# A change to a kernel

A Trainium2 kernel in raw Bass. Each change is traced through the code before it is run; then its result is given, and at the end why.

## The inputs

From the reference program:

~~~python
D_MODEL = 1024
BATCH = 1
SEQ = 256
DEPTH = 2
DEC_BATCH = 8
DEC_SEQ = 8
PAST_LEN = 256
PAGE_SIZE = 128
N_EVEN = (DEPTH + 1) // 2
N_ODD = DEPTH // 2
H_A = 8
HD_A = 64
ROT_DIM = HD_A // 4
ROPE_THETA = 500000.0
MOBA_BLOCK = 256
MOBA_TOPK = 3
Q_CHUNK = 64
H_R = 8
DK_R = 64
DV_R = 128
RET_CHUNK = 128
S5_GROUP = 16
S5_GROUPS = D_MODEL // S5_GROUP
S5_STATE = 64
MOE_GROUPS = 4
MOE_PER_GROUP = 8
N_EXPERTS = MOE_GROUPS * MOE_PER_GROUP
MOE_TOPK = 2
D_EXPERT = D_MODEL // 2
MOE_BLOCK = 128
A_W = H_A * HD_A
R_QK = H_R * DK_R
R_V = H_R * DV_R
IN_EVEN = 3 * A_W + 2 * R_QK + 2 * R_V
MIX_EVEN = A_W + R_V
SPLIT_EVEN = (A_W, 2 * A_W, 3 * A_W, 3 * A_W + R_QK, 3 * A_W + 2 * R_QK, 3 * A_W + 2 * R_QK + R_V)
NEG_INF = -1e30
EPS = 1e-6
kernel_name = 'hybrid_moba_retention_s5_hmoe_step'
~~~

The reference program's inputs, by name, type and shape:

~~~text
x_prompt: float32 [1, 256, 1024]
x_sample: float32 [8, 8, 1024]
cache_k: float32 [1, 20, 128, 8, 64]
cache_v: float32 [1, 20, 128, 8, 64]
state_ret: float32 [1, 8, 8, 64, 128]
state_s5_re: float32 [1, 8, 64, 64]
state_s5_im: float32 [1, 8, 64, 64]
page_table: int32 [8, 2]
norm1: float32 [2, 1024]
norm2: float32 [2, 1024]
norm_f: float32 [1024]
w_in_even: float32 [1, 1024, 4608]
w_out_even: float32 [1, 1536, 1024]
s5_lam_re: float32 [1, 64, 64]
s5_lam_im: float32 [1, 64, 64]
s5_log_dt: float32 [1, 64]
s5_b_re: float32 [1, 64, 64, 16]
s5_b_im: float32 [1, 64, 64, 16]
s5_c_re: float32 [1, 64, 16, 64]
s5_c_im: float32 [1, 64, 16, 64]
s5_d: float32 [1, 1024]
s5_w_glu: float32 [1, 1024, 2048]
s5_b_glu: float32 [1, 2048]
moe_w_group: float32 [2, 1024, 4]
moe_b_group: float32 [2, 4]
moe_w_expert: float32 [2, 1024, 32]
moe_b_expert: float32 [2, 32]
moe_w13: float32 [2, 32, 1024, 1024]
moe_w2: float32 [2, 32, 512, 1024]
~~~

## The kernel

This version passes the check below. Parts that the changes do not touch are left out, as marked.

~~~python
from contextlib import ExitStack, contextmanager
import concourse.bass as bass
import numpy as np
from concourse import mybir
F32 = mybir.dt.float32
I32 = mybir.dt.int32
U32 = mybir.dt.uint32
ALU = mybir.AluOpType
ACT = mybir.ActivationFunctionType
X = mybir.AxisListType.X
P = 128
D = 1024
KC = D // P
TILES = 3
ROWS = (128, 128, 64)
NTOK = sum(ROWS)
NSEQ, DSEQ = 8, 8
NS = NSEQ * DSEQ
H, HD = 8, 64
ROT = 8
DK, DV = 64, 128
PAGE = 128
IN_W = 4608
MIX_W = 1536
KM = MIX_W // P
# ... lines 26 to 43 left out
STRIP = [slice(32 * q, 32 * q + 32) for q in range(STRIPS)]
HI = slice(64, 128)
UNITS = 3
RING = 9
# ... lines 48 to 53 left out
def constants():
# ... lines 55 to 86 left out
    seq = (np.arange(NS)[:, None] // DSEQ == np.arange(NSEQ)[None]).astype(f)
# ... lines 88 to 93 left out
    n, kk = np.arange(NSEQ)[None, :, None], np.arange(NS)[None, None]
    own = np.where((kk // DSEQ == n) & (kk % DSEQ <= t), 0, NEG).astype(f)
    out["own"] = own.reshape(NS, NSEQ // 2, 2, NS).transpose(2, 0, 1, 3).reshape(P, NSEQ // 2, NS)
# ... lines 97 to 103 left out
    place = np.zeros((P, 2, 2, 32), f)
    for p in range(P):
        g2, c = divmod(p % 32, C5)
        for s2 in range(2):
            place[p, g2, s2, C5 * s2 + c] = 1
    out["place"] = place.reshape(P, P)
    tok = np.arange(P, dtype=f)[:, None] + 128 * np.arange(TILES, dtype=f)[None]
    out["token"] = tok.astype(f)
    out["heads"] = np.broadcast_to((np.arange(P)[:, None] % 32 // DSEQ == np.arange(4)[None])[:, :, None],
# ... lines 113 to 116 left out
        self.eng, self.sem, self.n = eng, sem, 0
# ... lines 118 to 125 left out
class Core:
# ... lines 127 to 129 left out
        self.nest, self.ctx, self.dirty = [], [], []
    def lasting_semaphores(self, ctx):
        def sem(name):
            return ctx.enter_context(self.nc.semaphore(name))
        self.w5_raw = [sem(f"w5_raw{b}") for b in range(2)]
        self.w5_out = [sem("w5_" + n) for n in ("fs_out", "cs_out", "a8_out")]
        self.ring_ready = [[sem(f"ring_ready{li}{r}") for r in range(RING)] for li in range(2)]
    @contextmanager
    def phase(self):
        self.nest.append([])
        with ExitStack() as ctx:
            self.ctx.append(ctx)
            yield ctx
# ... lines 143 to 161 left out
    def sem(self, name):
        s = self.ctx[-1].enter_context(self.nc.semaphore(name))
        assert s.num not in self.dirty, "too few clean semaphores"
        self.nest[-1].append(s.num)
        return s
    def sb(self, ctx, name, shape, dt=F32):
        return ctx.enter_context(self.nc.sbuf_tensor(name, shape, dt))
    def ps(self, ctx, name, shape):
        return ctx.enter_context(self.nc.psum_tensor(name, shape, F32))
def norm_phase(k, tag, gain, chunks, store, ahead=None, later=None, behind=None, gain_at=None):
    nc = k.nc
    with k.phase() as ctx:
        xn = later[0] if later else k.sb(ctx, f"xn_{tag}", [P, TILES, D])
        g = gain_at if gain_at is not None else k.sb(ctx, f"gain_{tag}", [P, D])
        ss = k.sb(ctx, f"ss_{tag}", [P, 4])
# ... lines 177 to 180 left out
        own, inv, root = k.sem(f"own_{tag}"), k.sem(f"inv_{tag}"), k.sem(f"root_{tag}")
# ... lines 182 to 187 left out
        with nc.Block() as block:
            @block.sync
            def _(sp):
# ... lines 191 to 196 left out
                if ahead:
                    ahead(sp)
# ... lines 199 to 201 left out
                if behind:
                    behind(sp)
# ... lines 204 to 206 left out
            def _(act):
                act.wait_ge(cleared, 1)
                nc.scalar.activation(rstd[:], ss[:], ACT.Sqrt).then_inc(warm, 1)
                act.wait_ge(warm, 1)
                for t in range(TILES):
# ... lines 212 to 214 left out
                    nc.scalar.activation(xn[0:r, t, :], k.h[0:r, t, :], ACT.Square,
                                         accum_out=ss[0:r, t:t + 1]).then_inc(squares, 1)
                act.wait_ge(inv, 1)
                nc.scalar.activation(rstd[:], ms[:], ACT.Sqrt).then_inc(root, 1)
# ... lines 219 to 225 left out
            def _(dve):
                nc.vector.memset(ss[:], 1.0).then_inc(cleared, 1)
# ... lines 228 to 232 left out
                o.do(nc.vector.tensor_scalar(ss[:], ss[:], 1.0 / D, EPS, ALU.mult, ALU.add))
                nc.vector.reciprocal(ms[:], ss[:]).then_inc(inv, 1)
                dve.wait_ge(root, 1)
# ... lines 236 to 259 left out
class S5Weights:
    def __init__(self, k, ctx, mix, spare):
        self.k = k
        def sb(name, shape, dt=F32):
            return k.sb(ctx, "w5_" + name, shape, dt)
# ... lines 265 to 270 left out
        self.t0, self.t1, self.fs = (mix[:, i, 512:MIX_W] for i in range(3))
# ... lines 272 to 280 left out
        S, v = self.k.nc.scalar, self.values()
# ... lines 282 to 287 left out
    def vector(self, dve):
# ... lines 289 to 293 left out
        lo, hi = slice(0, 64), slice(64, 128)
# ... lines 295 to 320 left out
        own.do(V.tensor_scalar(v["kf"], v["kf"], -big, None, ALU.add))
        st("a1", "kf", -6.28125, "ang")
# ... lines 323 to 328 stand in the diff
        ar, ai, wr, wi = self.ar, self.ai, self.wr, self.wi
        own.inc(V.memset(ar[:, 0], 1.0))
# ... lines 331 to 357 left out
        for half in range(2):
            j = slice(4 * half, 4 * half + 4)
# ... lines 360 to 367 left out
        own.do(V.tensor_copy(self.a8[:, 1], ai[:, CH]))
        own.inc(V.tensor_scalar(wi[lo], wi[lo], -1.0, None, ALU.mult))
# ... lines 370 to 375 stand in the diff
        G, own, raw = self.k.nc.gpsimd, self.own, self.raw[n % 2]
        g = slice(GL * n, GL * (n + 1))
# ... lines 378 to 413 left out
def in_proj_phases(k, z, gain, mix, qt, load_later, spare):
# ... lines 415 to 418 left out
    with k.phase() as ctx:
        def sb(name, shape, dt=F32):
            return k.sb(ctx, name, shape, dt)
# ... lines 422 to 429 left out
        tables = k.sem("turn_tables")
        weights = S5Weights(k, ctx, mix, spare)
        gcol, ss, ms = sb("gain_col", [P, KC]), sb("ss_in", [P, 4]), sb("ms_in", [P, 4])
# ... lines 433 to 444 left out
        S = {n: k.sem("at_" + n) for n in "roped pool own qt_turned qt_copied scores scaled probs p_turned p_copied pv mixed".split()}
# ... lines 446 to 469 left out
        with nc.Block() as block:
            @block.sync
            def _(sp):
# ... lines 473 to 476 left out
                weights.load(sp)
                for r in range(1, SLOTS_IN):
                    sp.dma_start(wr[:, r], w[:, :, r * NB:(r + 1) * NB]).then_inc(w_ready[r], 16)
                for t, name in ((rope, "rope"), (xpos, "xpos"), (causal, "causal")):
                    sp.dma_start(t[:], k.c[name]).then_inc(tables, 16)
# ... lines 482 to 495 left out
            def _(pool):
                own = Own(pool, S["pool"])
                pool.wait_ge(w_ready[0], 16)
                weights.gpsimd_first(pool)
                pool.wait_ge(tables, 48)
# ... lines 501 to 513 left out
                weights.gpsimd_rest(pool)
            @block.tensor
            def _(pe):
# ... lines 517 to 569 left out
                def step(slot):
                    if slot == slots[0]:
                        pe.wait_ge(ident_in, 16)
                    if slot in plan:
                        take[plan[slot][0]](*plan[slot][1:])
                    if slot in turns_r:
                        turn_r(turns_r[slot])
                for n in range(BLOCKS):
# ... lines 578 to 580 left out
                    for t in range(2):
# ... lines 582 to 596 left out
                        step((n, t))
                    if n % 2:
# ... lines 599 to 605 left out
                        step((n, 2))
            @block.scalar
            def _(act):
                def turn_qk(t):
                    act.wait_ge(S["qt_turned"], t + 1)
                    for g in range(2):
                        nc.scalar.copy(qt[:, 4 * g:4 * g + 4, P * t:P * t + ROWS[t]],
                                       ps[:, g].rearrange("p (c n) -> p c n", c=4)[:, :, 0:ROWS[t]]).then_inc(S["qt_copied"], 1)
                def scores(u):
# ... lines 615 to 618 left out
                    nc.scalar.activation(pr[:, :, 0:P * (t + 1)], sc[:, :, 0:P * (t + 1)], ACT.Exp).then_inc(S["probs"], 1)
# ... lines 620 to 624 left out
                def turn_r(m):
                    t, g = m // 2, m % 2
                    act.wait_ge(S["p_turned"], order[m])
                    nc.scalar.copy(qt[:, 8 + 4 * g:12 + 4 * g, P * t:P * t + ROWS[t]],
# ... lines 629 to 631 left out
                nc.scalar.activation(rstd[:, 3:4], ss[:, 3:4], ACT.Sqrt)
# ... lines 633 to 641 left out
                for t in range(TILES):
                    act.wait_ge(h_in[t], 16)
                    nc.scalar.activation(aside[t][0:ROWS[t]], k.h[0:ROWS[t], t, :], ACT.Square,
                                         accum_out=ss[0:ROWS[t], t:t + 1]).then_inc(squares, 1)
                act.wait_ge(inverted, 1)
                nc.scalar.activation(rstd[:, 0:3], ms[:, 0:3], ACT.Sqrt).then_inc(rooted, 1)
                act.wait_ge(rooted, 1)
                for n in range(BLOCKS):
# ... lines 650 to 653 left out
                    if n == 0:
                        weights.scalar(act)
                    for t in range(TILES):
                        step = plan.get((n, t))
                        if step and step[0] in take:
                            take[step[0]](*step[1:])
# ... lines 660 to 662 left out
            def _(dve):
# ... lines 664 to 683 left out
                def values(u):
                    t, hg = units[u]
                    dve.wait_ge(S["pv"], u + 1)
                    V.tensor_tensor(mix[:, t, hg * 256:(hg + 1) * 256].rearrange("p (j b d) -> p j b d", b=2, d=HD),
# ... lines 688 to 690 left out
                def rotate(t, n, ps, scale):
                    r, at = ROWS[t], n * NB
                    def heads(a):
# ... lines 694 to 696 left out
                    for part, lo, hi in pieces:
                        n_h = (hi - lo) // DK
                        co, si = (heads(xpos[0:r, t, i, part]).broadcast_to([r, n_h, DK // 2, 2]) for i in range(2))
                        x, y = heads(ps[:, lo:hi]), heads(rb[0:r, lo:hi])
# ... lines 701 to 711 left out
                def step(slot):
                    if slot in plan and plan[slot][0] in take:
                        take[plan[slot][0]](*plan[slot][1:])
                V.memset(ss[:], 1.0).then_inc(blank, 1)
                dve.wait_ge(x_in, 16)
# ... lines 717 to 722 stand in the diff
                dve.wait_ge(rooted, 1)
# ... lines 724 to 730 stand in the diff
                    if turned:
                        dve.wait_ge(done[0], n + 1)
                        rotate(0, n, zp[:, 0, n % 2, 0:NB], rstd[:, 0:1])
                        dve.sem_inc(rotated, 1)
                    step((n, 0))
# ... lines 736 to 739 left out
                    else:
                        V.tensor_scalar(z[:, 1, n * NB:(n + 1) * NB], zp[:, 1, n % 2, 0:NB], rstd[:, 1:2], None, ALU.mult
# ... lines 742 to 747 stand in the diff
                            if m in ROTATED:
                                rotate(2, m, zs[rows, 0:NB], rstd[rows, 2:3])
                                dve.sem_inc(copied[2], 1)
# ... lines 751 to 757 stand in the diff
    tables = {name: k.sb(ctx, "mixer_" + name, shape) for name, shape in places.items()}
    ready = k.sem("mixer_tables")
    def load(sp):
        for name, t in tables.items():
            sp.dma_start(t[:], k.c[name]).then_inc(ready, 16)
    return tables, ready, load
def even_mixer_phase(k, z, mix, qt, tables, tables_ready, spare):
    nc, c = k.nc, k.c
    PAIRS = NSEQ // 2
    with k.phase() as ctx:
        def sb(name, shape, dt=F32):
            return k.sb(ctx, name, shape, dt)
        dmat, dmat_s, dq, dk, dk_s, dc, own_mask = (tables[n] for n in "dmat dmat_s dq dk dk_s dc own".split())
        heads = tables["heads"][:].rearrange("p h d -> p (h d)")
# ... lines 772 to 780 left out
        ss = sb("ss_state", [P, NSEQ, 4, DV])
        tmp = sb("tmp_o", [P, H * DV])
        nrm, nrm2 = sb("nrm", [P, TILES, H]), sb("nrm2", [P, TILES, H])
        qb = sb("qb", [P, NSEQ, 320])
# ... lines 785 to 793 left out
        scs, prs = sb("scs", [P, 2, 320]), sb("prs", [P, 2, 320])
        prst = spare[:, 0:768].rearrange("p (a b n) -> p a b n", a=2, b=3)
# ... lines 796 to 801 stand in the diff
        po = k.ps(ctx, "mix_po", [P, 2, 512])
        pd = k.ps(ctx, "mix_pd", [P, 2, 512])
        S = {n: k.sem("mx_" + n) for n in (
            "pages states own x_back "
            "blank decayed_s ss_new "
            "att decayed ocross orr kd state st_copied st_final st_stored kvm qm "
            "qb s_scores s_scaled s_probs ps_turned ps_copied s_pv s_out s_stored s_loaded "
            "s_masked o_ready squares osq root osil gated squared zeroed ss_stored actown").split()}
        kv_ready = [k.sem(f"mx_kv_ready{m}") for m in range(PAIRS)]
        flat_state = "h d e -> (h d) e"
        with nc.Block() as block:
            @block.sync
            def _(sp):
                sp.dma_start(pages[:], k.i["page_table"].rearrange("(a n) p -> a (n p)", a=1)).then_inc(S["pages"], 16)
                sp.dma_start(ss[:], k.i["state_ret"][0].rearrange("n h d e -> n (h d) e")
                             .rearrange("n (c p) e -> p n c e", p=P)).then_inc(S["states"], 16)
                sp.wait_ge(S["pages"], 16)
                def attention_leaves(i, m):
                    sp.wait_ge(S["s_out"], i + 1)
                    sp.dma_start(k.d["smix"][m], so[:, m]).then_inc(S["s_stored"], 16)
                    sp.wait_ge(S["s_stored"], 16 * (i + 1))
                    for j in range(2):
                        n = 2 * m + j
                        sp.dma_start(mix[DSEQ * n:DSEQ * (n + 1), 2, 0:512].rearrange("t (h e) -> t h e", h=H),
                                     k.d["smix"][m, NS * j:NS * (j + 1)].rearrange("(h t) e -> t h e", t=DSEQ)
                                     ).then_inc(S["s_loaded"], 16)
                for m in PAIR_ORDER:
                    if m == 2:
                        sp.wait_ge(S["kd"], 2)
                        sp.wait_ge(S["kvm"], NSEQ)
                    elif m == 1:
# ... lines 833 to 837 left out
                            sp.dma_start(whole[2 * n + g], k.i["cache_kv"][bass.ds(page, 1)].rearrange("a p f -> p (a f)")
                                         ).then_inc(kv_ready[m], 16)
# ... lines 840 to 852 stand in the diff
                pool.wait_ge(tables_ready, 16 * 8)
                for t in range(2):
# ... lines 855 to 857 left out
                nc.gpsimd.memset(qb[:], 0.0).then_inc(S["zeroed"], 1)
                nc.gpsimd.memset(big[:], 0.0).then_inc(S["zeroed"], 1)
                for n in range(NSEQ):
# ... lines 861 to 863 left out
                for t in range(TILES):
# ... lines 865 to 867 left out
                    nc.gpsimd.tensor_tensor(mix[0:r, t, 512:MIX_W], mix[0:r, t, 512:MIX_W], z[0:r, t, GR:], ALU.mult
                                            ).then_inc(S["gated"], 1)
            @block.tensor
            def _(pe):
                def q_of(base, h, lo, n):
                    b = 64 * (h % 2)
                    return qt[b:b + 64, base + h // 2, lo:lo + n]
                for t in range(TILES):
# ... lines 876 to 898 left out
                    if t == 2:
                        pe.wait_ge(S["qm"], 1)
                        pe.wait_ge(S["states"], 16)
                        for h, n in [(4 * i + j, n) for i in range(2) for n in range(NSEQ) for j in range(4)]:
# ... lines 903 to 905 left out
                            last = nc.tensor.matmul(pd[at:at + NS, h % 2, (h // 4) * DV:(h // 4 + 1) * DV],
                                                    big[b:b + 64, lo:lo + 64], ss[b:b + 64, n, h // 2, :],
                                                    start=n == 0, stop=n == NSEQ - 1)
# ... lines 909 to 915 left out
                def state(n):
                    if n >= 2:
                        pe.wait_ge(S["ss_new"], n - 1)
# ... lines 919 to 923 left out
                def pair_scores(i):
                    m = PAIR_ORDER[i]
                    pe.wait_ge(kv_ready[m], 64)
                    if i >= 2:
                        pe.wait_ge(S["s_scaled"], i - 1)
                    for b in range(3):
                        for turn in range(2):
                            for strip in range(STRIPS):
                                j, half = divmod(strip, 2)
                                ch = 2 * half + turn
                                rhs = kv(2 * m + j, b, 0)[:, ch * P:(ch + 1) * P] if b < 2 else qt[:, 4 + ch, 256:320]
                                last = nc.tensor.matmul(ps[STRIP[strip], i % 2, b * P:b * P + (P, P, NS)[b]],
                                                        qb[:, 2 * m + j, ch * 64 + 32 * half:ch * 64 + 32 * half + 32], rhs,
                                                        start=turn == 0, stop=turn == 1)
                    last.then_inc(S["s_scores"], 1)
                def turn_probs(i):
                    pe.wait_ge(S["s_probs"], i + 1)
                    if i >= 2:
                        pe.wait_ge(S["ps_copied"], i - 1)
# ... lines 943 to 945 left out
                    last.then_inc(S["ps_turned"], 1)
                def values(i):
                    m = PAIR_ORDER[i]
                    pe.wait_ge(S["ps_copied"], i + 1)
# ... lines 950 to 958 left out
                    last.then_inc(S["s_pv"], 1)
                pe.wait_ge(S["qb"], 1)
# ... lines 961 to 963 left out
                pe.wait_ge(S["kvm"], NSEQ)
# ... lines 965 to 982 left out
            def _(act):
# ... lines 984 to 987 left out
                def squares(t):
                    r = ROWS[t]
                    act.wait_ge(S["orr"], t + 1)
                    for h in range(H):
                        last = nc.scalar.activation(sq[0:r, h], mix[0:r, t, 512 + h * DV:512 + (h + 1) * DV], ACT.Square,
                                                    accum_out=nrm2[0:r, t, h:h + 1])
                    last.then_inc(S["squared"], 1)
                def probs(i):
                    act.wait_ge(S["s_scaled"], i + 1)
                    if i >= 2:
                        act.wait_ge(S["ps_turned"], i - 1)
                    nc.scalar.activation(prs[:, i % 2, :], scs[:, i % 2, :], ACT.Exp, bias=sml[:, 0, i:i + 1],
                                         accum_out=sml[:, 1, i:i + 1]).then_inc(S["s_probs"], 1)
                def probs_copy(i):
                    act.wait_ge(S["ps_turned"], i + 1)
                    if i >= 2:
                        act.wait_ge(S["s_pv"], i - 1)
# ... lines 1005 to 1010 stand in the diff
                act.wait_ge(S["states"], 16)
                act.wait_ge(S["ocross"], 2)
                for ch in range(4):
                    nc.scalar.activation(ss[:, :, ch], ss[:, :, ch], ACT.Copy, scale=dc[:, 1, ch:ch + 1]).then_inc(S["decayed_s"], 1)
# ... lines 1015 to 1019 left out
                squares(2)
                probs_copy(0)
# ... lines 1022 to 1030 stand in the diff
                V = nc.vector
# ... lines 1032 to 1038 stand in the diff
                                              qt[64 * b:64 * b + 64, 0:4, 256:320].rearrange("p c (n t) -> p n c t", t=DSEQ)))
# ... lines 1040 to 1047 stand in the diff
                        dve.sem_inc(S["qm"], 1)
                    r = ROWS[t]
                    dve.wait_ge(S["att"], t + 1)
# ... lines 1051 to 1065 left out
                    o_dst = mix[0:r, t, 512:MIX_W]
                    o_ps = po[0:r].rearrange("p a b -> p (a b)")
                    if t == 0:
# ... lines 1069 to 1074 stand in the diff
                        for src, j in lots:
                            cols = len(range(4)[j])
                            own.inc(V.tensor_tensor(tmp[0:r].rearrange("p (j b e) -> p b j e", b=2, e=DV)[:, :, j],
# ... lines 1078 to 1084 left out
                def add_state(n):
                    dve.wait_ge(S["state"], n + 3)
                    V.tensor_tensor(ss[:, n].rearrange("p c e -> p (c e)"), pt[:, n % 2], ss[:, n].rearrange("p c e -> p (c e)"), ALU.add
                                    ).then_inc(S["ss_new"], 1)
                def softmax_in(i):
                    m = PAIR_ORDER[i]
                    dve.wait_ge(S["s_scores"], i + 1)
                    if i >= 2:
                        dve.wait_ge(S["s_probs"], i - 1)
# ... lines 1094 to 1097 left out
                    V.tensor_scalar(sml[:, 0, i:i + 1], sml[:, 2, i:i + 1], -1.0, None, ALU.mult).then_inc(S["s_scaled"], 1)
                def place(i):
                    dve.wait_ge(S["s_pv"], i + 1)
                    own.do(V.reciprocal(sml[:, 2, i:i + 1], sml[:, 1, i:i + 1]))
                    V.scalar_tensor_tensor(out=msk[:, i % 2, :], in0=po[:, i % 2, 0:256], scalar=sml[:, 2, i:i + 1],
                                           in1=heads, op0=ALU.mult, op1=ALU.mult).then_inc(S["s_masked"], 1)
                    dve.wait_ge(S["s_masked"], i + 1)
                    V.tensor_reduce(so[:, PAIR_ORDER[i], :], msk[:, i % 2, :].rearrange("p (h e) -> p e h", h=4), X, ALU.add
                                    ).then_inc(S["s_out"], 1)
# ... lines 1107 to 1110 left out
                softmax_in(1)
                for n in range(4, NSEQ):
# ... lines 1113 to 1132 stand in the diff
    with k.phase() as ctx:
        mixT = k.sb(ctx, "mixT", [P, KM, NTOK])
# ... lines 1135 to 1137 left out
        nr = NormRoute(k, ctx, 0, place, route, pt, small, acc[:, 0])
        w_ready = [k.sem(f"wo_ready{n}") for n in range(LOTS)]
        turned, copied, done = k.sem("mix_turned"), k.sem("mix_copied"), k.sem("op_done")
        with nc.Block() as block:
            @block.sync
            def _(sp):
                for n in range(LOTS):
                    s = slice(n * KM // LOTS, (n + 1) * KM // LOTS)
                    sp.dma_start(wo[:, s], w[:, s]).then_inc(w_ready[n], 16)
                nr.load(sp)
                behind(sp)
                sp.wait_ge(done, 4)
                last_units(sp)
            @block.gpsimd
            def _(pool):
                nr.tables(pool)
# ... lines 1154 to 1156 left out
            def _(pe):
                def product(t, c, half):
                    return nc.tensor.matmul(acc[:, 2 * t + half, :], mixT[:, c, P * t:P * (t + 1)],
                                            wo[:, c, half * 512:(half + 1) * 512], start=c == 0, stop=c == KM - 1)
# ... lines 1161 to 1164 left out
                for m in range(9):
                    t, g = m // 3, m % 3
# ... lines 1167 to 1172 stand in the diff
                    last.then_inc(turned, 1)
                pe.wait_ge(copied, 9)
# ... lines 1175 to 1180 left out
                def short_tile(chunks):
                    for c in chunks:
                        for half in range(2):
                            last = nc.tensor.matmul(acc[64 * half:64 * half + 64, 4, :], mixT[:, c, 256:320],
                                                    wo[:, c, half * 512:(half + 1) * 512], start=c == 0, stop=c == KM - 1)
# ... lines 1186 to 1215 left out
            def _(act):
                act.wait_ge(nr.made, 1)
                nr.warm(ACT.Sqrt)
# ... lines 1219 to 1225 left out
                nr.root(act, 0)
# ... lines 1227 to 1229 left out
                nr.root(act, 2)
# ... lines 1231 to 1237 left out
                nr.root(act, 1)
                nr.logits_out(act, 1)
                nr.warm(ACT.Exp)
# ... lines 1241 to 1273 left out
    def sb(name, shape, dt=F32):
        return k.sb(ctx, f"{name}{li}", shape, dt)
# ... lines 1276 to 1298 left out
class TokenRows:
    def __init__(self, k, ctx, li):
        self.all = k.sb(ctx, f"token_rows{li}", [P, TILES * D + KC * NTOK])
        self.xT = self.all[:, 0:KC * NTOK].rearrange("p (c n) -> p c n", c=KC)
        self.xn = self.all[:, KC * NTOK:].rearrange("p (t d) -> p t d", t=TILES)
        self.mix = self.all[:, 0:TILES * MIX_W].rearrange("p (t d) -> p t d", t=TILES)
class NormRoute:
    def __init__(self, k, ctx, li, place, route, turn, small, by_token):
        self.k, self.li, self.route, self.turn, self.small, self.by_token = k, li, route, turn, small, by_token
        self.xn = place.xn
        def sb(name, shape, dt=F32):
            return k.sb(ctx, f"{name}_r{li}", shape, dt)
        self.gcol = sb("gain_chunks", [P, KC])
        self.hT = sb("hT", [P, KC, P]) if li else place.all[:, 0:KC * P].rearrange("p (c n) -> p c n", c=KC)
        self.w, self.bias, self.before = sb("wr", [P, KC, 64]), sb("br", [P, NL]), sb("before", [P, P])
        self.fold, self.ones, self.count_up = sb("fold", [P, NL]), sb("ones", [P, P]), sb("count_up", [P, NE])
        self.start = sb("start", [P, NE])
        self.ss, self.ms, self.rstd = sb("ss", [P, 4]), sb("ms", [P, 4]), sb("rstd", [P, 4])
# ... lines 1317 to 1342 left out
    def tables(self, pool):
        G, route = self.k.nc.gpsimd, self.route
        G.memset(self.w[:], 0.0).then_inc(self.blank, 1)
        G.memset(self.bias[:], NEG).then_inc(self.blank, 1)
        G.memset(self.ss[:], 1.0).then_inc(self.cleared, 1)
# ... lines 1348 to 1415 left out
    def square(self, act, t, half=None):
# ... lines 1417 to 1422 left out
        self.k.nc.scalar.activation(self.xn[0:r, t, cols], self.k.h[0:r, t, cols], ACT.Square,
                                    accum_out=self.ss[0:r, at:at + 1]).then_inc(self.squared, 1)
    def root(self, act, t):
        act.wait_ge(self.inverted, ORDER.index(t) + 1)
        self.k.nc.scalar.activation(self.rstd[:, t:t + 1], self.ms[:, t:t + 1], ACT.Sqrt).then_inc(self.rooted, 1)
# ... lines 1428 to 1435 left out
    def leave_a(self, act, t, half=0):
        self.leave(act, self.k.nc.scalar.copy, t, half, 0, self.left_a)
    def leave_v(self, dve, t, half=1):
# ... lines 1439 to 1448 left out
    def gates(self, act):
        S = self.k.nc.scalar
        act.wait_ge(self.shifted, 1)
        S.activation(self.route["ge"][:], self.goh[:], ACT.Exp).then_inc(self.exps, 1)
        act.wait_ge(self.shifted, 2)
        S.activation(self.route["ee"][:], self.dd[:], ACT.Exp).then_inc(self.exps, 1)
    def invert(self, dve, t):
        V, n = self.k.nc.vector, ORDER.index(t)
        ss, ms = self.ss[:, t:t + 1], self.ms[:, t:t + 1]
# ... lines 1458 to 1461 left out
        V.reciprocal(ms, ss).then_inc(self.inverted, 1)
# ... lines 1463 to 1507 left out
def experts_phase(k, li, route, ring, place, after=None, final=None):
    nc = k.nc
    V, S = nc.vector, nc.scalar
# ... lines 1511 to 1516 left out
    with k.phase() as ctx:
        def sb(name, shape, dt=F32):
            return k.sb(ctx, f"{name}_e{li}", shape, dt)
# ... lines 1520 to 1616 left out
        with nc.Block() as block:
# ... lines 1618 to 1757 left out
            def _(act):
# ... lines 1759 to 1795 left out
                if final:
                    S.activation(f_root[:, 3:4], f_ss[:, 3:4], ACT.Sqrt)
                    for t in range(TILES):
# ... lines 1799 to 1802 left out
                        S.activation(f_root[:, t:t + 1], f_ms[:, t:t + 1], ACT.Sqrt).then_inc(f_rooted, 1)
            @block.vector
            def _(dve):
# ... lines 1806 to 1902 left out
                def step(b):
                    dve.wait_ge(m_own, PER_MORE * b + 1)
                    for t in range(TILES):
                        for j in range(2):
                            V.tensor_scalar(one[j][:, t, 0:SLOT], route["lane"][:, 0:SLOT], dmore[:, t, j:j + 1], None, ALU.is_equal
                                            ).then_inc(m_own, 1)
                    dve.wait_ge(m_own, PER_MORE * b + 7)
                    for t in range(TILES):
                        V.tensor_tensor(pick[mb][:, t, 0:SLOT], one[0][:, t, 0:SLOT], one[1][:, t, 0:SLOT], ALU.add).then_inc(m_own, 1)
                        V.tensor_scalar(part[:, t, 0:SLOT], one[0][:, t, 0:SLOT], route["weight"][:, t, 0:1], None, ALU.mult
                                        ).then_inc(m_own, 1)
                    dve.wait_ge(m_own, PER_MORE * b + 13)
                    for t in range(TILES):
                        V.scalar_tensor_tensor(out=mixw[mb][:, t, 0:SLOT], in0=one[1][:, t, 0:SLOT], scalar=route["weight"][:, t, 1:2],
                                               in1=part[:, t, 0:SLOT], op0=ALU.mult, op1=ALU.add).then_inc(m_own, 1)
                    dve.wait_ge(m_own, PER_MORE * b + 16)
                    dve.sem_inc(m_picked, 1)
                    dve.wait_ge(m_gathered, b + 1)
                    V.tensor_tensor(xgT[mb][:].rearrange("p c n -> p (c n)")[:, 0:KC * SLOT].rearrange("p (c n) -> p c n", c=KC),
                                    xps[:, 0, 0:KC * SLOT].rearrange("p (c n) -> p c n", c=KC),
                                    gain[:].unsqueeze(2).broadcast_to([P, KC, SLOT]), ALU.mult).then_inc(m_xcopied, 1)
                    dve.wait_ge(m_back, b + 1)
                    V.tensor_copy(back[mb][0:SLOT, :], hps[0:SLOT, P:P + NTOK]).then_inc(m_bcopied, 1)
                    dve.wait_ge(m_silu, b + 1)
                    V.tensor_tensor(by_turn(hid[HI, :]), columns(gu[0][HI, 0:WIDE]), columns(act_g[HI, :]), ALU.mult).then_inc(m_hidden, 1)
                    dve.wait_ge(m_turned, b + 1)
                    V.tensor_copy(hidT[:].rearrange("p j n -> p (j n)"), hps[:, 0:P]).then_inc(m_copied, 1)
                    dve.wait_ge(m_y, b + 2)
                    for s in range(STRIPS):
                        V.tensor_copy(y4[mb][0:SLOT, WIDE * s:WIDE * (s + 1)], yps[STRIP[s], 0:WIDE]).then_inc(m_own, 1)
                    dve.wait_ge(m_own, PER_MORE * b + 20)
                    dve.sem_inc(m_ycopied, 1)
                    for m in range(NO):
                        dve.wait_ge(m_combed, NO * b + m + 1)
                        dve.wait_ge(m_added, NO * b + m + 1)
                        t, half = OUTS[m]
                        if t < 2:
                            V.tensor_tensor(h_part(t, half), cps[m % 2][:], h_part(t, half), ALU.add).then_inc(m_added, 1)
                        else:
                            V.tensor_tensor(h_part(2, 0), cps[m % 2][0:64, :], h_part(2, 0), ALU.add).then_inc(m_own, 1)
                            V.tensor_tensor(h_part(2, 1), cps[m % 2][64:128, :], h_part(2, 1), ALU.add).then_inc(m_added, 1)
                    dve.wait_ge(m_added, NO * b + NO + 1)
                    V.tensor_scalar(dmore[:], dmore[:], -float(SLOT), None, ALU.add).then_inc(m_own, 1)
# ... lines 1946 to 2001 left out
def s5_phase(k, place, arena, early, zT, glu):
    nc = k.nc
    V, S, G = nc.vector, nc.scalar, nc.gpsimd
    flat = arena[:].rearrange("p r n -> p (r n)")
    with k.phase() as ctx:
        def sb(name, shape, dt=F32):
            return k.sb(ctx, "s5_" + name, shape, dt)
# ... lines 2009 to 2031 left out
        ss, ms, rstd = sb("ss", [P, 4]), sb("ms", [P, 4]), sb("rstd", [P, 4])
# ... lines 2033 to 2076 left out
        with nc.Block() as block:
            @block.sync
            def _(sp):
# ... lines 2080 to 2085 left out
                sp.dma_start(early["cs"], k.d["s5_cs"]).then_inc(early["cs_in"], 16)
# ... lines 2087 to 2093 left out
                for i, n in enumerate(("re", "im")):
                    sp.dma_start(k.o[f"s5_{n}_prompt"][0, 0], fout[:, 0, i * S5:(i + 1) * S5]).then_inc(early["out_s"], 16)
                    sp.dma_start(k.o[f"s5_{n}_sample"][0].rearrange("n g p -> g n p"), fout[:, 1:, i * S5:(i + 1) * S5]
                                 ).then_inc(early["out_s"], 16)
            @block.gpsimd
            def _(pool):
                own = Own(pool, q["pool_own"])
                pool.wait_ge(early["fs_in"], 16)
# ... lines 2102 to 2122 left out
            def _(pe):
# ... lines 2124 to 2130 left out
                pe.wait_ge(early["fs_in"], 16)
# ... lines 2132 to 2142 left out
                pe.wait_ge(early["gain_in"], 32)
# ... lines 2144 to 2175 left out
                pe.wait_ge(early["cs_in"], 16)
# ... lines 2177 to 2223 left out
            def _(act):
                act.wait_ge(q["cleared"], 1)
                S.activation(rstd[:, 3:4], ss[:, 3:4], ACT.Sqrt)
                for t in range(TILES):
                    r = ROWS[t]
                    S.activation(xn[0:r, t, :], k.h[0:r, t, :], ACT.Square, accum_out=ss[0:r, t:t + 1]).then_inc(q["squared"], 1)
                act.wait_ge(q["inverted"], 1)
                S.activation(rstd[:, 0:TILES], ms[:, 0:TILES], ACT.Sqrt).then_inc(q["rooted"], 1)
# ... lines 2232 to 2270 left out
            def _(dve):
                own = Own(dve, q["own"])
                tt = V.tensor_tensor
                V.memset(ss[:], 1.0).then_inc(q["cleared"], 1)
# ... lines 2275 to 2278 left out
                V.reciprocal(ms[:], ss[:]).then_inc(q["inverted"], 1)
                dve.wait_ge(q["rooted"], 1)
                dve.wait_ge(early["gain_in"], 32)
# ... lines 2282 to 2329 left out
def glu_phase(k, zT, glu, behind, freed, place, route, states_out):
    nc = k.nc
    V = nc.vector
    with k.phase() as ctx:
# ... lines 2334 to 2343 left out
        with nc.Block() as block:
# ... lines 2345 to 2416 left out
            def _(act):
# ... lines 2418 to 2425 left out
                nr.warm(ACT.Sqrt)
                nr.square(act, 0)
                nr.root(act, 0)
# ... lines 2429 to 2433 left out
                nr.root(act, 2)
# ... lines 2435 to 2442 left out
                nr.warm(ACT.Sqrt)
                nr.square(act, 1, 1)
                nr.leave_a(act, 1, 1)
                nr.root(act, 1)
                nr.logits_out(act, 1)
                nr.warm(ACT.Exp)
# ... lines 2449 to 2507 left out
def program(nc, ins, outs, consts, scratch):
    k = Core(nc, ins, outs, consts, scratch)
    with ExitStack() as ctx:
# ... lines 2511 to 2513 left out
        with ExitStack() as memory:
            place = TokenRows(k, memory, 0)
            mix = place.mix
            with k.phase() as qc:
                z = k.sb(qc, "z", [P, TILES, IN_W])
                qt = k.sb(qc, "qt", [P, 16, NTOK])
                tables, tables_ready, load_tables = mixer_tables(k, qc)
# ... lines 2521 to 2527 stand in the diff
            ring = WeightRing(k, 0, [arena[:, r] for r in range(RING)])
            wo = flat[:, (RING - 3) * 4096:].rearrange("p (c n) -> p c n", c=KM)
            def early(sp):
                for unit in range(RING - 3):
                    ring.load(sp, unit)
# ... lines 2533 to 2539 stand in the diff
                zT = place.xT
                glu = {"blocks": [arena[:, r].rearrange("p (c n) -> p c n", c=KC) for r in (3, 4, 0, 1)],
                       "ready": [k.sem(f"glu_w{n}") for n in range(4)]}
                def load_s5(sp, y_done):
                    sp.wait_ge(y_done, NE - 2)
                    sp.dma_start(early["gain"], ins["norm1"][1].partition_broadcast(P)).then_inc(early["gain_in"], 16)
                    sp.dma_start(early["sel"], k.c["place"]).then_inc(early["gain_in"], 16)
                    sp.dma_start(early["fs"], k.d["s5_fs"]).then_inc(early["fs_in"], 16)
                experts_phase(k, 0, route, ring, place, load_s5)
                s5_phase(k, place, arena, early, zT, glu)
                ring = WeightRing(k, 1, [arena[:, r] for r in (5, 6, 7, 8, 2, 3, 4, 0, 1)])
                def ahead(sp):
# ... lines 2552 to 2556 left out
                glu_phase(k, zT, glu, ahead, freed, place, route, early["out_s"])
            yp = outs["y_prompt"].rearrange("b (t p) d -> t p (b d)", p=P)
            final = {"gain": ins["norm_f"], "rows": [yp[0], yp[1], outs["y_sample"].rearrange("n t d -> (n t) d")]}
            experts_phase(k, 1, route, ring, place, final=final)
# ... lines 2561 to 2563 left out
def laid_out(inputs):
    re, im = (np.transpose(inputs["s5_lam_" + n][0]) for n in ("re", "im"))
    dt = np.broadcast_to(inputs["s5_log_dt"][0][None], (S5, G5))
    half = np.stack([re, im, dt], 1)
# ... lines 2568 to 2574 left out
    out["s5_state"] = np.concatenate([s_re, s_im], 0).reshape(P, NSEQ * G5)
# ... lines 2576 to 2582 left out
OUTPUTS = (("y_prompt", (1, 256, D)), ("y_sample", (NSEQ, DSEQ, D)),
           ("k_prompt", (1, 1, 2, PAGE, H, HD)), ("v_prompt", (1, 1, 2, PAGE, H, HD)),
           ("k_sample", (1, NSEQ, DSEQ, H, HD)), ("v_sample", (1, NSEQ, DSEQ, H, HD)),
           ("ret_prompt", (1, 1, H, DK, DV)), ("ret_sample", (1, NSEQ, H, DK, DV)),
           ("s5_re_prompt", (1, 1, G5, S5)), ("s5_im_prompt", (1, 1, G5, S5)),
           ("s5_re_sample", (1, NSEQ, G5, S5)), ("s5_im_sample", (1, NSEQ, G5, S5)))
SCRATCH = (("s5_fs", (P, G5 * P)), ("s5_cs", (P, G5 * (CH + 1) * C5)), ("s5_a8", (P, 2 * G5)), ("smix", (NSEQ // 2, P, HD)))
# ... lines 2590 to 2609 left out
~~~

## The check

Each version is built for the chip and then run in the instruction-level simulator with its race detector on. The run must end, and the outputs must be finite and agree with the reference within bounds. A version can fail by a data race, a semaphore race, a deadlock, NaN or inf, wrong values, a read of memory that it has not written, or a refusal by the build. The simulator fills memory that was never written with NaN and refuses most reads of bytes that still belong to an earlier tile.

## Change 1, to the kernel above

~~~diff
--- before.py
+++ after.py
@@ -323,6 +323,7 @@
         st("a2", "kf", -(2 * np.pi - 6.28125), "a1")
         V.tensor_scalar(v["a2"], v["a2"], 3.1415925, -3.1415925, ALU.min, ALU.max).then_inc(self.a_ok, 1)
         exp("mag", v["x"])
+        yield
         dve.wait_ge(self.e2, 2)
         do("cs", "sh", "sh", ALU.mult)
         own.do(V.tensor_scalar(v["cs"], v["cs"], -2.0, 1.0, ALU.mult, ALU.add))
@@ -370,6 +371,7 @@
         own.inc(V.tensor_scalar(ar[hi], ar[hi], -1.0, None, ALU.mult))
         own.do(V.tensor_scalar(ai[:], ai[:], -1.0, None, ALU.mult))
         dve.sem_inc(self.ready, 1)
+        yield
     def raw_load(self, pool, n):
         pool.dma_start(self.raw[n % 2].rearrange("p k c g -> p (k c g)"), self.k.i["s5_bc"][:, n]).then_inc(self.raw_in[n % 2], 16)
     def lot(self, pool, n):
@@ -717,6 +719,8 @@
                 dve.wait_ge(g_in, 16)
                 for c in range(KC // 2, KC):
                     V.tensor_scalar(k.xT[:, c, :], k.xT[:, c, :], gcol[:, c:c + 1], None, ALU.mult).then_inc(gained_v, 1)
+                small_state = weights.vector(dve)
+                next(small_state)
                 dve.wait_ge(squares, TILES)
                 own.do(V.tensor_scalar(ss[:], ss[:], 1.0 / D, EPS, ALU.mult, ALU.add))
                 V.reciprocal(ms[:], ss[:]).then_inc(inverted, 1)
@@ -724,7 +728,7 @@
                 own.do(V.tensor_copy(rstd[64:128, 2:3], rstd[0:64, 2:3]))
                 for t in range(TILES):
                     dve.wait_ge(h_in[t], 16)
-                weights.vector(dve)
+                next(small_state)
                 dve.wait_ge(tables, 48)
                 for n in range(BLOCKS):
                     turned = n in ROTATED
@@ -742,6 +746,7 @@
                                         ).then_inc(copied[1], 1)
                     step((n, 1))
                     if n % 2:
+                        step((n, 2))
                         dve.wait_ge(done[2], n // 2 + 1)
                         for half in range(2):
                             m, rows = n - 1 + half, slice(64 * half, 64 * half + 64)
@@ -751,7 +756,6 @@
                             else:
                                 V.tensor_scalar(z[0:NS, 2, m * NB:(m + 1) * NB], zs[rows, 0:NB], rstd[rows, 2:3], None, ALU.mult
                                                 ).then_inc(copied[2], 1)
-                        step((n, 2))
 def mixer_tables(k, ctx):
     places = {"dmat": [P, H, P], "dmat_s": [NS, H, NS], "dq": [P, TILES, H], "dk": [P, H], "dk_s": [NS, NSEQ, H],
               "dc": [P, 2, 4], "own": [P, NSEQ // 2, NS], "heads": [P, 4, HD]}
@@ -796,6 +800,7 @@
         sq = z[:, 0, KA:QR].rearrange("p (h e) -> p h e", e=DV)
         so = sb("so", [P, PAIRS, HD])
         sml = sb("sml", [P, 3, PAIRS])
+        ahead = sb("ahead", [P, 1])
         msk = tmp[:, 0:512].rearrange("p (a b) -> p a b", a=2)
         pt = k.ps(ctx, "mix_pt", [P, 2, 512])
         ps = k.ps(ctx, "mix_ps", [P, 2, 512])
@@ -840,13 +845,8 @@
                 sp.wait_ge(S["s_pv"], 2)
                 sp.dma_start(k.h[:, 0:2, :], k.i["x_prompt"].rearrange("b (t p) d -> p (b t) d", p=P)).then_inc(S["x_back"], 16)
                 sp.dma_start(k.h[0:NS, 2, :], k.i["x_sample"].rearrange("b t d -> (b t) d")).then_inc(S["x_back"], 16)
-                sp.wait_ge(S["ss_new"], NSEQ)
-                sp.dma_start(k.o["ret_sample"][0].rearrange("n h d e -> n (h d) e")
-                             .rearrange("n (c p) e -> p n c e", p=P), ss[:]).then_inc(S["ss_stored"], 16)
                 for i, m in enumerate(PAIR_ORDER):
                     attention_leaves(i, m)
-                sp.wait_ge(S["s_loaded"], 32 * PAIRS)
-                sp.wait_ge(S["ss_stored"], 16)
                 sp.wait_ge(S["x_back"], 32)
             @block.gpsimd
             def _(pool):
@@ -1005,6 +1005,11 @@
                     own.inc(nc.scalar.copy(prst[:, i % 2, 0:2, :], pd[:, i % 2, 0:2 * P].rearrange("p (a b) -> p a b", b=P)))
                     own.do(nc.scalar.copy(prst[0:NS, i % 2, 2, :], pd[0:NS, i % 2, 2 * P:3 * P]))
                     act.sem_inc(S["ps_copied"], 1)
+                def ss_leaves(half):
+                    n = slice(NSEQ // 2 * half, NSEQ // 2 * (half + 1))
+                    act.wait_ge(S["ss_new"], NSEQ // 2 * (half + 1))
+                    act.dma_start(k.o["ret_sample"][0].rearrange("n h d e -> n (h d) e")
+                                  .rearrange("n (c p) e -> p n c e", p=P)[:, n], ss[:, n]).then_inc(S["ss_stored"], 16)
                 squares(0)
                 act.wait_ge(S["squared"], 1)
                 squares(1)
@@ -1022,9 +1027,14 @@
                 for i in range(1, PAIRS):
                     probs(i)
                     probs_copy(i)
-                act.wait_ge(S["osq"], 1)
-                nc.scalar.activation(nrm2[:], nrm[:], ACT.Sqrt).then_inc(S["root"], 1)
+                    if i < 3:
+                        ss_leaves(i - 1)
+                    if i == 2:
+                        act.wait_ge(S["osq"], 1)
+                        nc.scalar.activation(nrm2[:], nrm[:], ACT.Sqrt).then_inc(S["root"], 1)
+                        nc.scalar.activation(ahead[:], heads[:, 0:1], ACT.Exp)
                 act.wait_ge(S["st_stored"], 16)
+                act.wait_ge(S["ss_stored"], 32)
             @block.vector
             def _(dve):
                 own = Own(dve, S["own"])
@@ -1032,7 +1042,6 @@
                 V.memset(nrm2[:], 1.0).then_inc(S["blank"], 1)
                 dve.wait_ge(tables_ready, 16 * 8)
                 def sample_queries():
-                    dve.wait_ge(S["zeroed"], 2)
                     for b in range(2):
                         own.inc(V.tensor_copy(qb[64 * b:64 * b + 64].rearrange("p n (c x) -> p n c x", x=80)
                                               [:, :, :, b * DSEQ:(b + 1) * DSEQ],
@@ -1040,8 +1049,8 @@
                     own.sync()
                     dve.sem_inc(S["qb"], 1)
                 for t in range(TILES):
-                    if t == 1:
-                        sample_queries()
+                    if t == 2:
+                        dve.wait_ge(S["zeroed"], 2)
                         own.do(V.tensor_copy(big[:].rearrange("p (n x) -> p n x", x=264)[:, :, 0:256]
                                              .rearrange("p n (c y) -> p n c y", y=64)[:, :, :, 0:DSEQ],
                                              qt[:, 8:12, 256:320].rearrange("p c (n t) -> p n c t", t=DSEQ)))
@@ -1069,6 +1078,8 @@
                         dve.wait_ge(S["o_ready"], 1)
                         V.tensor_copy(o_dst, o_ps).then_inc(S["orr"], 1)
                     else:
+                        if t == 2:
+                            sample_queries()
                         dve.wait_ge(S["ocross"], t)
                         lots = [(pd[0:r], slice(0, 4))] if t == 1 else [(pd[NS * q:NS * q + NS, :, 0:2 * DV], slice(q, 4, 2))
                                                                         for q in range(2)]
@@ -1113,20 +1124,21 @@
                     add_state(n)
                 place(0)
                 softmax_in(2)
-                place(1)
                 dve.wait_ge(S["squared"], TILES)
                 own.do(V.tensor_scalar(nrm2[:], nrm2[:], 1.0 / DV, EPS, ALU.mult, ALU.add))
                 V.reciprocal(nrm[:], nrm2[:]).then_inc(S["osq"], 1)
+                place(1)
                 place(2)
                 softmax_in(3)
-                place(3)
                 dve.wait_ge(S["root"], 1)
                 for t in range(TILES):
                     r = ROWS[t]
                     dve.wait_ge(S["gated"], t + 1)
                     o = mix[0:r, t, 512:MIX_W].rearrange("p (h e) -> p h e", e=DV)
                     own.inc(V.tensor_tensor(o, o, nrm2[0:r, t].unsqueeze(2).broadcast_to([r, H, DV]), ALU.mult))
-def out_proj_phase(k, mix, wo, behind, last_units, place, route):
+                place(PAIRS - 1)
+    return S["s_loaded"], 32 * PAIRS
+def out_proj_phase(k, mix, wo, behind, last_units, place, route, attended):
     nc = k.nc
     w = k.i["w_out_even"].rearrange("e (p c) n -> p (e c) n", c=KM)
     LOTS = 4
@@ -1167,6 +1179,8 @@
                     r = ROWS[t]
                     if m >= 2:
                         pe.wait_ge(copied, m - 1)
+                    if m == 6:
+                        pe.wait_ge(*attended)
                     for i in range(4):
                         last = nc.tensor.transpose(pt[:, m % 2, i * P:i * P + r], mix[0:r, t, 4 * g + i:MIX_W:KM],
                                                    k.ident[0:r, 0:r])
@@ -2521,7 +2535,7 @@
                 with ExitStack() as xc:
                     k.xT = k.sb(xc, "xT0", [P, KC, NTOK])
                     in_proj_phases(k, z, ins["norm1"][0], mix, qt, load_tables, place.all[:, TILES * MIX_W:])
-                even_mixer_phase(k, z, mix, qt, tables, tables_ready, place.all[:, TILES * MIX_W:])
+                attended = even_mixer_phase(k, z, mix, qt, tables, tables_ready, place.all[:, TILES * MIX_W:])
             route = moe_route(k, memory, 0)
             arena = k.sb(memory, "arena", [P, RING, 4096])
             flat = arena[:].rearrange("p r n -> p (r n)")
@@ -2533,7 +2547,7 @@
             def late(sp):
                 for unit in range(RING - 3, RING):
                     ring.load(sp, unit)
-            out_proj_phase(k, mix, wo, early, late, place, route)
+            out_proj_phase(k, mix, wo, early, late, place, route, attended)
             with k.phase():
                 early = {"fs": flat[:, 28672:36864], "cs": flat[:, 0:9216], "gain": flat[:, 24576:25600], "sel": flat[:, 25600:25728]}
                 early.update({n: k.sem("s5_" + n) for n in ("fs_in", "cs_in", "gain_in", "out_s")})
~~~

### Trace

1. Hunks in order.
- `S5Weights.vector` gains two `yield`s, one before `dve.wait_ge(self.e2, 2)` and one at the end. The in-projection's vector stream calls `next(small_state)` before the `squares` wait and again where `weights.vector(dve)` stood.
- `step((n, 2))` moves ahead of `dve.wait_ge(done[2], n // 2 + 1)`.
- The mixer gains SBUF tile `ahead` [P, 1].
- Sync loses the `ss_new` wait, the `ret_sample` store, and the `s_loaded` and `ss_stored` waits.
- Scalar gains `ss_leaves`, two half stores on `ss_stored`, an earlier `root`, an Exp into `ahead`, and a wait of 32.
- The `zeroed` wait and the `big` copy go from t == 1 to t == 2. `sample_queries` goes into the else branch at t == 2.
- `place(1)` follows `osq`; `place(PAIRS - 1)` goes last.
- The mixer returns `S["s_loaded"], 32 * PAIRS`, and `out_proj_phase` waits on it at m == 6.

2. The generator. The call alone emits nothing. The first `next` emits up to the first `yield`, after `exp("mag", v["x"])`. The second emits from `dve.wait_ge(self.e2, 2)` to `dve.sem_inc(self.ready, 1)` and stops at the last `yield`. Two yields and two `next` calls: no StopIteration, and no instruction is lost.

3. Can the early half deadlock? Scalar runs `act.wait_ge(inverted, 1)`, the Sqrt, `act.wait_ge(rooted, 1)`, and only at n == 0 `weights.scalar(act)`. Vector now emits the first half before `V.reciprocal(ms[:], ss[:]).then_inc(inverted, 1)`. A wait in that half on `weights.scalar` would close a cycle. The one printed wait on a scalar-looking counter, `self.e2`, stands after the yield. `a_ok` is an increment made by vector. Lines 289 to 320 are left out, so other waits there cannot be excluded. `weights.load(sp)` is issued on sync near its start, with no printed wait ahead of it. The printed lines show no cycle.

4. Does the early half share bytes with the squares? Scalar writes `aside[t][0:ROWS[t]]` while vector writes `v["kf"]`, `v["a2"]` and the rest. The former order put `dve.wait_ge(squares, TILES)` between them. The homes of `aside` and of `values()` are left out; the overlap cannot be established from what is printed. This stays a risk.

5. `step((n, 2))`, for n = 1, a middle n and the last odd n. Tensor issues the tile 2 products, lines 599 to 605, then its own `step((n, 2))`. If vector's plan entry waits on tensor's work of that slot, tensor reaches it after the products for `done[2]`. Those products belong to this n, and the result that vector has not yet evacuated is their own. Only the next odd n can need `copied[2]` for reuse, and vector gives that increment later in the same trip. Scalar steps through (n, 0), (n, 1), (n, 2) in the same order. The plan itself is left out; no printed wait makes the slot depend on the evacuation it now precedes.

6. The mixer's query hunk. Pool increments `zeroed` after the memsets of `qb` and `big`. At t == 2 vector waits for 2, fills `big` and increments `qm`. `sample_queries` then writes `qb` under that same wait. Tensor waits on `qm` only in its `t == 2` branch and on `qb` after the loop. Vector reaches t == 2 after `ocross` 1, a product of tile 1, so tensor need not have passed `qm`. `qb` is incremented before vector waits on `ocross` 2 and itself needs nothing from tensor's later work. Both reads remain behind their writers.

7. The state store. `add_state(n)` increments `ss_new` in order n = 0..7. `ss_leaves(0)` waits for 4 and reads `ss[:, 0:4]`; `ss_leaves(1)` waits for 8 and reads `ss[:, 4:8]`. Matching slices are taken from the DRAM view, so all eight sequences leave. The two DMAs add 32, and only the full 32 is awaited, which fits the Trainium skill's DMA page: a partial count of two DMAs in flight on one semaphore does not show which has landed. `ss` is freed only after that wait. A DMA issued from Scalar is allowed hardware DGE.

8. Is there a cycle between scalar and vector? Vector: adds up to n = 7, `place(0)`, `softmax_in(2)`, `squared` 3, `osq`, `place(1)`, `place(2)`, `softmax_in(3)`, `root`. Scalar at i = 1: probabilities, copy, `ss_new` 4. At i = 2: `s_scaled` 3, copy, `ss_new` 8, `osq`, `root`, Exp. At i = 3: `s_scaled` 4. `squares(2)` was issued before the loop, so `squared` can reach 3. `place(2)` needs `s_pv` 3, fed by `ps_copied` 3, which scalar gives before waiting on `osq`. There is no cycle.

9. `nrm2` and `ahead`. The Sqrt overwrites `nrm2` after `osq`, so vector's reads for the reciprocal have finished. Vector's multiplies by `nrm2` wait on `root`. The Exp reads `heads[:, 0:1]`, loaded under `tables_ready`; vector waited for 128 before it made `osq`, and scalar waited on `osq`, so the load is ordered. Nobody reads `ahead`, and its shape matches its input. The tile adds 4 bytes a partition before any padding; no total can be formed.

10. `place(3)` last. It reads `po[:, 1, 0:256]` and writes `msk[:, 1]`, inside `tmp`. `place(1)` and its reduce precede it on vector, and the final multiplies touch `mix[..., 512:MIX_W]`, not `tmp`. No `values(4)` exists to overwrite `po`. Sync's last `attention_leaves` waits on `s_out` 4, which `place(3)` still supplies.

11. The loads now left in flight. Each `attention_leaves` waits for `s_stored` before the loads, so `so` has been read before it is freed. Eight loads give 128 = `32 * PAIRS`. They write `mix[0:64, 2, 0:512]`, in `place.all`, which outlives the phase. In out-projection, m = 0..5 read tiles 0 and 1; m = 6 is t = 2, the first reader, behind `pe.wait_ge(*attended)`. The bytes are covered.

12. Is the semaphore still valid there? `sem` enters it in `self.ctx[-1]`, the mixer phase's stack, and both that phase and `qc` end before out-projection. A clear at either exit would race with the late increments and could leave the wait short of 128. Against immediate reuse stands `assert s.num not in self.dirty`, which holds ended numbers back. When dirty numbers are cleared is not printed. The printed lines show neither a clear nor reuse before m == 6; the concern remains open.

13. Weighing. No fault is established in the printed lines. The riskiest new access is tensor's read of `mix` tile 2 at m == 6, closed for bytes by `pe.wait_ge(*attended)` at 128, provided that the ended phase's semaphore keeps its count. Its clearing is the leading possible fault, a semaphore race; overlap of `aside` with the small-state values is next. The forecast is a pass, with clear reserve.

Verdict before the run: it passes the check (chance of passing: 60 in 100).

### Result

The version failed with a semaphore race.

~~~text
SemaphoreRace: Pool (I-2274) clears semaphore 195:mx_s_loaded from 128 to 0 but is not ordered after these increments of it, which may then land after it:
  SP (I-1496) (incremented it to 16)
  SP (I-1497) (incremented it to 32)
  SP (I-1501) (incremented it to 48)
  SP (I-1502) (incremented it to 64)
  SP (I-1506) (incremented it to 80)
  SP (I-1507) (incremented it to 96)
  SP (I-1511) (incremented it to 112)
  SP (I-1512) (incremented it to 128)
~~~

## Trying a fix

Step 12 of the trace left this open. Pool's I-2274 clears `mx_s_loaded` from 128 to 0, unordered after SP's eight increments, because change 1 drops `sp.wait_ge(S["s_loaded"], 32 * PAIRS)`. The count must outlive the phase, as those of `lasting_semaphores` do.

~~~diff
--- before.py
+++ after.py
@@ -134,4 +134,5 @@
         self.w5_raw = [sem(f"w5_raw{b}") for b in range(2)]
         self.w5_out = [sem("w5_" + n) for n in ("fs_out", "cs_out", "a8_out")]
+        self.mix_loaded = sem("mix_loaded")
         self.ring_ready = [[sem(f"ring_ready{li}{r}") for r in range(RING)] for li in range(2)]
     @contextmanager
@@ -811,5 +812,5 @@
             "blank decayed_s ss_new "
             "att decayed ocross orr kd state st_copied st_final st_stored kvm qm "
-            "qb s_scores s_scaled s_probs ps_turned ps_copied s_pv s_out s_stored s_loaded "
+            "qb s_scores s_scaled s_probs ps_turned ps_copied s_pv s_out s_stored "
             "s_masked o_ready squares osq root osil gated squared zeroed ss_stored actown").split()}
         kv_ready = [k.sem(f"mx_kv_ready{m}") for m in range(PAIRS)]
@@ -830,5 +831,5 @@
                         sp.dma_start(mix[DSEQ * n:DSEQ * (n + 1), 2, 0:512].rearrange("t (h e) -> t h e", h=H),
                                      k.d["smix"][m, NS * j:NS * (j + 1)].rearrange("(h t) e -> t h e", t=DSEQ)
-                                     ).then_inc(S["s_loaded"], 16)
+                                     ).then_inc(k.mix_loaded, 16)
                 for m in PAIR_ORDER:
                     if m == 2:
@@ -1138,5 +1139,5 @@
                     own.inc(V.tensor_tensor(o, o, nrm2[0:r, t].unsqueeze(2).broadcast_to([r, H, DV]), ALU.mult))
                 place(PAIRS - 1)
-    return S["s_loaded"], 32 * PAIRS
+    return k.mix_loaded, 32 * PAIRS
 def out_proj_phase(k, mix, wo, behind, last_units, place, route, attended):
     nc = k.nc
~~~

`mix_loaded` is entered through `lasting_semaphores`, outside `nest`, so the mixer's exit should not clear it. It is used once, receives eight increments of 16, and tensor waits for 128 before reading tile 2. The mixer holds the same number of semaphores; later phases have one fewer to draw from, which could trip the assertion on clean semaphores. The overlap of `aside` with the early vector half is the other reserve. A pass is likely. Chance of passing: 82 in 100.

The patched version passed the check.

The run confirms that the message is gone once `mix_loaded` holds the count outside the mixer's list, and that the assertion on clean semaphores still holds; the patched version was not run on a chip. The patch cures the fault and adds no wait: the loads may still cross the phase's end. It gives up one semaphore that later phases could have drawn. How a phase ends and clears the numbers in `nest` stands in lines 143 to 161, left out, so the try rested on the printed lists and on the message.

## Why change 1 failed

The rule comes from the message: a clear must be ordered after every earlier increment of the semaphore, which may otherwise land after the clear. Before the change, sync's wait for the full count inside the phase supplied that order. Tensor's wait at m == 6 stands in the next phase and did not supply it.

Chip: not run. The DMA page puts a completion increment after the data lands, so without an order a clear could precede some increments and leave a wrong count. Whether it would also catch tensor's wait short depends on where the clear stands, which is not printed.

The trace in hindsight. Step 12 found the place but left it open, and step 13 then forecast a pass. Printed code already spoke against that: `self.nest[-1].append(s.num)` lists each phase semaphore, the assertion "too few clean semaphores" with `self.dirty` suggests that ended numbers are cleaned later, and `lasting_semaphores` keeps counters outside those lists. Step 12 also asked chiefly whether a clear or reuse came before m == 6; the message objects to any clear not ordered after the increments.

The overlap of `aside` that step 4 suspected would be in the patched version too, which drew no complaint.

To carry over. When a change moves the last wait on a phase's semaphore into a later phase, check who owns and clears that semaphore, and that the clear is ordered after every increment, DMA completions included.
